# A change to a kernel

A Trainium2 kernel in Tile. Each change is traced through the code before it is run; then its result is given, and at the end why.

## The inputs

From the reference program:

~~~python
D_MODEL = 1024
BATCH = 1
SEQ = 256
DEPTH = 1
DEC_BATCH = 1
DEC_SEQ = 2048
PAST_LEN = 128
GLA_HEADS = 4
GLA_WIDTH = D_MODEL // 2
GLA_DV = GLA_WIDTH // GLA_HEADS
GLA_DK = GLA_DV // 2
GLA_KWIDTH = GLA_HEADS * GLA_DK
GLA_GATE_RANK = 16
GLA_GATE_TAU = 16.0
GLA_CHUNK = 64
SGU_HEADS = 4
SGU_WIDTH = D_MODEL // 4
SGU_HEAD_DIM = SGU_WIDTH // SGU_HEADS
SGU_CHUNK = 128
POOL_WINDOWS = (2, 4, 8, 16)
POOL_GROUPS = len(POOL_WINDOWS)
POOL_WIDTH = D_MODEL // 4
POOL_GROUP_DIM = POOL_WIDTH // POOL_GROUPS
MIX_WIDTH = GLA_WIDTH + SGU_WIDTH + POOL_WIDTH
D_FF = ((8 * D_MODEL // 3 + 127) // 128) * 128
EPS = 1e-6
IN_PARTS = (GLA_KWIDTH, GLA_KWIDTH, GLA_WIDTH, GLA_WIDTH, 2 * GLA_GATE_RANK,
            SGU_WIDTH, SGU_WIDTH, POOL_WIDTH)
IN_WIDTH = sum(IN_PARTS)
IN_SPLITS = tuple(int(s) for s in np.cumsum(IN_PARTS)[:-1])
kernel_name = "hybrid_gla_sgu_pool_encoder"
_first_inputs = setup_inputs
_narrow_inputs = setup_inputs
~~~

The reference program's inputs, by name, type and shape:

~~~text
x_prompt: float32 [1, 256, 1024]
x_sample: float32 [1, 2048, 1024]
norm1_g: float32 [1, 1024]
w_in: float32 [1, 1024, 2336]
gla_gate_w2: float32 [1, 2, 16, 256]
gla_gate_b: float32 [1, 2, 256]
gla_norm_g: float32 [1, 512]
sgu_ln_g: float32 [1, 256]
sgu_ln_b: float32 [1, 256]
sgu_w: float32 [1, 4, 128, 128]
sgu_b: float32 [1, 4, 128]
pool_w: float32 [1, 4, 64, 64]
pool_scale: float32 [1, 256]
w_o: float32 [1, 1024, 1024]
norm2_g: float32 [1, 1024]
w_ffn_in: float32 [1, 1024, 5632]
conv_w: float32 [1, 3, 2816]
conv_b: float32 [1, 2816]
w_ffn_out: float32 [1, 2816, 1024]
norm_f: float32 [1024]
~~~

## The kernel

This version passes the check below. Parts that the changes do not touch are left out, as marked.

~~~python
import heapq
from contextlib import ExitStack
import numpy as np
import concourse.bass as bass
import concourse.tile as tile
from concourse import mybir
from concourse._compat import with_exitstack
F32 = mybir.dt.float32
F32R = mybir.dt.float32r
U8 = mybir.dt.uint8
AF = mybir.ActivationFunctionType
ALU = mybir.AluOpType
PSUM = bass.MemoryType.PSUM
DRAM = bass.MemoryType.DRAM
P = 128
D = 1024
KD = D // P
S_SAMPLE = 2048
S_PROMPT = 256
T = S_SAMPLE + S_PROMPT
NT = T // P
DFF = 2816
NJ = DFF // P
EPS = 1e-6
W1C = 1312
W2C = 1024
NRAW = 4
NAO = 10
NSR = 3
NT1 = 7
NX = 8
AB = dict(acc=2, sq=1, hh=2, rb=1)
HG = 4
FG = 4
GD0 = (1, 2, 2, 2, 2, 2)
GD1 = (2, 2, 2, 3, 2, 2)
GD2 = (1, 1, 1, 1, 1, 1)
HP = (5, 3, 3, 3)
MAN = ("DVE", "Activation", "Pool", "SP")
G1 = (0, 512, 896, 1312)
PARTS = (4, 3, 3, 4, 4, 4)
NU = max(PARTS)
CW = 292
C_ID = 0
C_TF = 128
C_TB = 256
C_MF = 384
C_MB = 512
C_CI = 640
C_IW = 642
C_EL = 644
C_ER = 660
C_N = 676
V_G1 = 0
V_SO = 8
V_G2 = 16
V_NF = 24
V_SB = 32
V_CW = 36
V_CB = V_CW + 3 * NJ
V_N = V_CB + NJ
CH = 288
BLOCKS = [
# ... lines 64 to 67 left out
SUPERS = [(12, 4), (8, 4), (16, 2), (4, 4), (0, 4)]
class Pipe:
    def __init__(self):
        self.pos, self.n, self.heap = 0, 0, []
    def add(self, gen, delay=0):
        self.n += 1
        heapq.heappush(self.heap, (self.pos + delay, self.n, gen))
    def step(self):
        at, n, gen = heapq.heappop(self.heap)
        try:
            d = next(gen)
        except StopIteration:
            return
        heapq.heappush(self.heap, (max(at, self.pos) + d, n, gen))
    def tick(self):
        self.pos += 1
        while self.heap and self.heap[0][0] <= self.pos:
            self.step()
    def flush(self):
        while self.heap:
            self.step()
@with_exitstack
def trunk(ctx: ExitStack, tc: tile.TileContext, xT, wa, wb, gw2, gb, rows, wsT, plw, wo, w1, w2, vec, cst, yT):
    nc = tc.nc
    V, SC, GP, TE, SY = nc.vector, nc.scalar, nc.gpsimd, nc.tensor, nc.sync
    const = ctx.enter_context(tc.tile_pool(name="const", bufs=1))
    rawp = ctx.enter_context(tc.tile_pool(name="rawp", bufs=NRAW, side="right"))
    psp = ctx.enter_context(tc.tile_pool(name="psp", bufs=1, space=PSUM))
    dr = ctx.enter_context(tc.tile_pool(name="dr", bufs=1, space=DRAM))
    ctx.enter_context(tc.manual_schedule(engines={mybir.EngineType.PE}))
    def ps(name):
        return psp.tile([P, 512], F32, tag="ps", name=name, bufs=5)
    def pmt(name):
        return psp.tile([P, 512], F32, tag="pm", name=name, bufs=3)
    def rawt(name):
        return rawp.tile([P, 1024], F32, tag="raw", name=name)
    d_q = [dr.tile([P, 512], F32, name=f"dq{i}") for i in range(NT)]
    d_o = [dr.tile([P, 512], F32, name=f"do{i}") for i in range(NT)]
    d_e = [dr.tile([P, 512], F32, name=f"de{i}") for i in range(NT)]
    d_c = [dr.tile([P, 2, 2, P], F32, name=f"dc{i}") for i in range(NT)]
    d_w = [dr.tile([P, KD, P], F32, name=f"dw{c}") for c in range(KD)]
    d_x = {s: dr.tile([P, KD, n * P], F32, name=f"dx{s}") for s, n in SUPERS}
    d_h = {s: dr.tile([P, KD, n * P], F32, name=f"dh{s}") for s, n in SUPERS}
    cs = const.tile([P, C_N], F32, name="cs")
    vc = const.tile([P, V_N], F32, name="vc")
    ident = cs[:, C_ID:C_ID + P]
    tri = const.tile([P, 2, P], F32R, name="tri")
    msk = const.tile([P, 2, P], U8, name="msk")
    ones = const.tile([P, P], F32, name="ones")
    V.memset(ones, 1.0)
    mhalf = const.tile([P, 8], F32, name="mhalf")
    V.memset(mhalf, -0.5)
    rr = const.tile([P, NT], F32, name="rr")
    rh = const.tile([P, NT], F32, name="rh")
    cc = const.tile([P, NT, 4], F32, name="cc")
    r2 = const.tile([P, NT], F32, name="r2")
    def split(hi, lo, src, scale=None, eng=None):
        if scale is None:
            SC.activation(hi, src, AF.Copy)
            (eng or V).tensor_tensor(out=lo, in0=src, in1=hi.bitcast(F32), op=ALU.subtract)
        else:
            SC.activation(hi, src, AF.Copy, scale=scale)
            V.scalar_tensor_tensor(out=lo, in0=src, scalar=scale, in1=hi.bitcast(F32),
                                   op0=ALU.mult, op1=ALU.subtract)
    def mm3(out, lh, ll, rhs_h, rhs_l, first, last):
        TE.matmul(out, lh, rhs_h, start=first, stop=False)
        TE.matmul(out, lh, rhs_l, start=False, stop=False)
        TE.matmul(out, ll, rhs_h, start=False, stop=last)
    h4 = lambda t_: t_.rearrange("p (h d) -> p h d", h=4)
    v4 = lambda t_: t_.rearrange("p (h e d) -> p h e d", h=4, e=2)
    pipe, hpipe, hjobs = Pipe(), Pipe(), []
    SC.preload_act_table_set("natural_log_exp_and_others")
    pre = {}
    def pool(name, bufs, side=None):
        return tc.alloc_tile_pool(name=name, bufs=bufs, side=side, reuse_waits="tile")
    xpool = pool("xpool", 2)
    if True:
# ... lines 145 to 148 left out
        wh = [wp.tile([P, 2, W1C], F32R, name=f"wk{k}") for k in range(KD)]
        XW = 16 + P
        PAD = 8
        xs, post = {}, {}
        def load1(i):
            xt = xpool.tile([P, KD, P], F32, tag="xt", name="xt")
            SY.dma_start(out=xt, in_=xT[i])
            xs[i] = [xt]
        def prep1(i):
            xt = xs[i][0]
            xh = xpool.tile([P, KD, P], F32R, tag="xh", name="xh")
            xl = xpool.tile([P, KD, P], F32R, tag="xl", name="xl")
            split(xh, xl, xt)
            sq = sp.tile([P, KD, P], F32, tag="sq", name="sq", bufs=1)
            SC.activation(sq, xt, AF.Square)
            GP.tensor_tensor(out=sq[:, 0:4], in0=sq[:, 0:4], in1=sq[:, 4:8], op=ALU.add)
            GP.tensor_tensor(out=sq[:, 0:2], in0=sq[:, 0:2], in1=sq[:, 2:4], op=ALU.add)
            GP.tensor_tensor(out=sq[:, 0], in0=sq[:, 0], in1=sq[:, 1], op=ALU.add)
            xs[i] = (xh, xl, sq)
        load1(0)
        SY.dma_start(out=vc, in_=vec)
        HW1 = W1C // 2
        for k in range(KD):
            for a in range(2):
                raw = rawt("rawa")
                SY.dma_start(out=raw[:, 0:HW1], in_=wa[k][:, a * HW1:(a + 1) * HW1])
                split(wh[k][:, 0, a * HW1:(a + 1) * HW1], wh[k][:, 1, a * HW1:(a + 1) * HW1], raw[:, 0:HW1],
                      vc[:, V_G1 + k:V_G1 + k + 1])
            if k == 0:
                prep1(0)
                load1(1)
            if k == 1:
                prep1(1)
        SY.dma_start(out=cs, in_=cst)
        V.tensor_copy(tri[:, 0, :], cs[:, C_TF:C_TF + P])
        V.tensor_copy(tri[:, 1, :], cs[:, C_TB:C_TB + P])
# ... lines 185 to 189 left out
        SY.dma_start(out=zr[96:98, 0:512], in_=gb)
        zw = sp.tile([98, 512], F32R, name="zw", bufs=1)
        SC.activation(zw, zr[:, 0:512], AF.Copy)
        V.tensor_tensor(out=zw[32:64], in0=zr[32:64, 0:512], in1=zw[32:64].bitcast(F32), op=ALU.subtract)
        zl = sp.tile([98, 512], F32R, tag="qd", name="zl", bufs=1)
        V.tensor_tensor(out=zl[96:98], in0=zr[96:98, 0:512], in1=zw[96:98].bitcast(F32), op=ALU.subtract)
        SY.dma_start(out=zw[97:98].bitcast(F32), in_=zl[97:98].bitcast(F32))
        pw = sp.tile([P, 2, P], F32, name="pw", bufs=1)
        SY.dma_start(out=pw, in_=plw)
        NZ = 2
        af = [sp.tile([P, 512], F32, name=f"af{i}", bufs=1) for i in range(NZ)]
        ab = [sp.tile([P, 512], F32, name=f"ab{i}", bufs=1) for i in range(NZ)]
        for t_ in af + ab:
            GP.memset(t_, 0.0)
        lrs = [sp.tile([98, P], F32R, name=f"lrs{i}", bufs=1) for i in range(NZ)]
        for t_ in lrs:
            GP.memset(t_[96:98].bitcast(F32), 1.0)
        def stat1(i):
            pss = ps("pss")
            TE.matmul(pss[:, 0:1], xs[i][2][:, 0], ones[:, 0:1], start=True, stop=True)
            ms = sp.tile([P, 1], F32, tag="ms", name="ms")
            V.tensor_scalar(out=ms, in0=pss[:, 0:1], scalar1=1.0 / D, scalar2=EPS, op0=ALU.mult, op1=ALU.add)
            GP.tensor_tensor(out=rr[:, i:i + 1], in0=ms, in1=mhalf[:, 0:1], op=ALU.pow)
            GP.tensor_scalar(out=rh[:, i:i + 1], in0=rr[:, i:i + 1], scalar1=0.5, scalar2=None, op0=ALU.mult)
        def evac1(i, p1, pm, g):
            c0, c1 = G1[g], G1[g + 1]
            SC.activation(p1[:, c0:c1], pm[g][:, 0:c1 - c0], AF.Copy, scale=rr[:, i:i + 1])
        def main1(tiles):
            p1 = {i: sp.tile([P, W1C], F32, tag="p1", name="p1", bufs=3) for i in tiles}
            pm = {i: [(ps if n else pmt)(f"pm{g}") for g in range(3)] for n, i in enumerate(tiles)}
            def mm(i, k, g):
                xh, xl, _ = xs[i]
                c0, c1 = G1[g], G1[g + 1]
                mm3(pm[i][g][:, 0:c1 - c0], xh[:, k], xl[:, k], wh[k][:, 0, c0:c1], wh[k][:, 1, c0:c1], k == 0, k == KD - 1)
                pipe.tick()
# ... lines 225 to 247 left out
        def post1(i, p1):
# ... lines 249 to 253 left out
            lr3 = sp.tile([P, 3, 32], F32, tag="lr3", name="lr3", bufs=1)
# ... lines 255 to 262 left out
            xp = sp.tile([P, 2, 2 * PAD + P], F32, tag="xp", name="xp", bufs=3)
# ... lines 264 to 267 left out
            e1 = sp.tile([P, 512], F32, tag="e1", name="e1", bufs=1)
# ... lines 269 to 271 left out
            la = sp.tile([P, 512], F32, tag="la", name="la", bufs=1)
            V.scalar_tensor_tensor(out=la, in0=pz, scalar=0.0, in1=e1, op0=ALU.min, op1=ALU.subtract)
            lah = sp.tile([P, 512], F32R, tag="lah", name="lah", bufs=1)
            lal = sp.tile([P, 512], F32R, tag="lal", name="lal", bufs=1)
# ... lines 276 to 297 left out
            qd = sp.tile([P, 512], F32, tag="qd", name="qd", bufs=1)
            kd = sp.tile([P, 512], F32, tag="kd", name="kd", bufs=1)
            SC.activation(qd, pg, AF.Exp)
            SC.activation(kd, pg, AF.Exp, scale=-1.0)
            ee = sp.tile([P, 4, 2], F32, tag="ee", name="ee")
# ... lines 303 to 316 left out
            qT = sp.tile([P, 512], F32, tag="qT", name="qT")
            kT = sp.tile([P, 512], F32, tag="kT", name="kT", bufs=1)
# ... lines 319 to 325 left out
            if not last_of:
                nx = sp.tile([P, 512], F32, tag="sx", name="sx")
# ... lines 328 to 346 left out
            at = sp.tile([P, 512], F32, tag="at", name="at", bufs=1)
# ... lines 348 to 352 left out
            os_ = sp.tile([P, 512], F32, tag="os", name="os", bufs=1)
            SC.activation(os_, po, AF.Copy)
            GP.dma_start(out=d_o[i], in_=os_)
        def pool_tile(i, xp, first, last):
            W = 2 * PAD + P
            s2 = sp.tile([P, 2, W], F32, tag="s2", name="s2", bufs=1)
            s4 = sp.tile([P, 2, W], F32, tag="s4", name="s4", bufs=1)
            s8 = sp.tile([P, W], F32, tag="s8", name="s8", bufs=1)
            s16 = sp.tile([P, W], F32, tag="s16", name="s16", bufs=1)
# ... lines 362 to 365 left out
            dd = sp.tile([P, 2, P], F32, tag="dd", name="dd", bufs=1)
# ... lines 367 to 376 left out
            co = sp.tile([P, 2, 2, P], F32R, tag="co", name="co", bufs=1)
# ... lines 378 to 408 left out
    if True:
# ... lines 410 to 413 left out
        wh = [wp.tile([P, 2, W2C], F32R, name=f"vk{k}") for k in range(KD)]
        ws = wp.tile([P, 4, P], F32, name="ws")
        rw = wp.tile([P, 512], F32, name="rw")
        xs, ld = {}, {}
        ready = pipe.pos + 34
        def hold(d):
            return max(d, ready - pipe.pos)
        def load2(i):
            xt = xpool.tile([P, KD, P], F32, tag="xt", name="xt2")
            SY.dma_start(out=xt, in_=xT[i])
            first_of, last_of = i in (0, 16), i in (15, 17)
            sl = sp2.tile([P, 512], F32, tag="sl", name="sl", bufs=3)
# ... lines 426 to 433 left out
            qT = sp2.tile([P, 512], F32, tag="qT", name="qT2")
            SY.dma_start(out=qT, in_=d_q[i])
            oi = sp2.tile([P, 512], F32, tag="oi", name="oi")
            SY.dma_start(out=oi, in_=d_o[i])
            xh = xpool.tile([P, KD, P], F32R, tag="xh", name="xh2")
            xl = xpool.tile([P, KD, P], F32R, tag="xl", name="xl2")
# ... lines 440 to 448 left out
        def gla2(i, box):
# ... lines 450 to 454 left out
            sq = sp2.tile([P, 512], F32, tag="sq", name="sq2", bufs=1)
            SC.activation(sq, oi, AF.Square)
            so = sp2.tile([P, 4], F32, tag="so", name="so")
# ... lines 458 to 464 left out
        def sgu2(i, pm, get, t0):
            uv = sp2.tile([P, 512], F32, tag="uv", name="uv")
            SC.activation(uv, pm, AF.Gelu_apprx_tanh, scale=rr[:, i:i + 1])
            bs = sp2.tile([P, 8], F32, tag="bs", name="bs")
            V.bn_stats(out=bs[:, 0:6], in_=uv[:, 256:512])
            mv = sp2.tile([P, 2], F32, tag="mv", name="mv")
# ... lines 471 to 473 left out
            vn = sp2.tile([P, 256], F32, tag="vn", name="vn")
# ... lines 475 to 492 left out
        def gate2(i, pm, box, get, t0):
            oi, so = ld[i][2], box["so"]
            th = sp2.tile([P, 512], F32, tag="th", name="th")
# ... lines 496 to 506 left out
        def pool2(i, get, t0):
            mh, ml = get()
            SY.dma_start(out=mh[:, 6:8, t0:t0 + P].bitcast(F32), in_=d_c[i][:, 0])
            SY.dma_start(out=ml[:, 6:8, t0:t0 + P].bitcast(F32), in_=d_c[i][:, 1])
            return
            yield
        def main2(i, n, get, t0):
            pipe.add(pool2(i, get, t0), hold(6))
            xh, xl = xs[i]
            box = {}
            pipe.add(gla2(i, box), 2)
            pm = [pmt(f"qm{g}") for g in range(2)]
            def mm(k, g):
                mm3(pm[g], xh[:, k], xl[:, k], wh[k][:, 0, g * 512:(g + 1) * 512], wh[k][:, 1, g * 512:(g + 1) * 512],
                    k == 0, k == KD - 1)
                hpipe.tick()
                pipe.tick()
            if n == 0:
                for k in range(KD):
                    for g in (1, 0):
                        mm(k, g)
                pipe.add(sgu2(i, pm[1], get, t0))
            else:
                for k in range(KD):
                    mm(k, 1)
                pipe.add(sgu2(i, pm[1], get, t0))
                for k in range(KD):
                    mm(k, 0)
            pipe.add(gate2(i, pm[0], box, get, t0))
        def wo_load(c):
            raws = []
            for a in range(2):
                rv = box2["acc"].tile([P, 4, P], F32, tag="wr", name="wr", bufs=2)
                SY.dma_start(out=rv, in_=d_w[c][:, 4 * a:4 * a + 4])
                raws.append(rv)
            oh = box2["o"].tile([P, KD, P], F32R, tag="oh", name="oh")
            ol = box2["o"].tile([P, KD, P], F32R, tag="ol", name="ol")
            return raws, oh, ol
        def wo_split(w, a):
            raws, oh, ol = w
            split(oh[:, 4 * a:4 * a + 4], ol[:, 4 * a:4 * a + 4], raws[a])
        def xr_load(s, m, c):
            xr = box2["o"].tile([P, 4, P], F32, tag="xr", name="xr")
            SY.dma_start(out=xr[:, 0:m], in_=xT[s:s + m, :, c].rearrange("i p t -> p i t"))
            return xr
        def stat2(s, m, acc, alloc):
            pn = ps("pn2")
            for q in range(m):
                o = q % 2 * P
                TE.matmul(pn[:, q:q + 1], acc[q // 2][:, o:o + P], ones[:, 0:1], start=True, stop=True)
            V.tensor_scalar(out=r2[:, s:s + m], in0=pn[:, 0:m], scalar1=1.0 / D, scalar2=EPS, op0=ALU.mult, op1=ALU.add)
            GP.tensor_tensor(out=r2[:, s:s + m], in0=r2[:, s:s + m], in1=mhalf[:, 0:m], op=ALU.pow)
            hjobs.append((s, m, alloc))
            if len(hjobs) == 1:
                hpipe.add(hmake())
            return
            yield
        def hmake():
            while hjobs:
                s, m, alloc = hjobs[0]
                for o in range(0, m * P, 256):
                    rb = alloc("rb")
                    for q in range(2):
                        i = s + o // P + q
                        SC.activation(rb[:, q * P:(q + 1) * P], ident, AF.Copy, scale=r2[:, i:i + 1])
                    yield 4
                    pr = ps("pr2")
                    TE.matmul(pr[:, 0:256], ones, rb[:, 0:256], start=True, stop=True)
                    SC.activation(rb[:, 0:256], pr[:, 0:256], AF.Copy)
                    last = None
                    for c in range(KD + 1):
                        if c < KD:
                            h = alloc("hh")
                            SY.dma_start(out=h[:, 0:256], in_=d_x[s][:, c, o:o + 256])
                        if c:
                            V.scalar_tensor_tensor(out=last[:, 0:256], in0=last[:, 0:256], scalar=vc[:, V_G2 + c - 1:V_G2 + c],
                                                   in1=rb[:, 0:256], op0=ALU.mult, op1=ALU.mult)
                            SY.dma_start(out=d_h[s][:, c - 1, o:o + 256], in_=last[:, 0:256])
                        last = h
                        yield HG
                hjobs.pop(0)
        def out2(s, m, get, between=None):
            mh, ml = get()
            n = m * P
            width = 256
            alloc = atmp if between else lambda name: box2["acc"].tile([P, 256], F32, tag=name, name=name, bufs=AB[name])
            acc = [alloc("acc") for _ in range(0, n, width)]
            nxt = wo_load(0), xr_load(s, m, 0)
            for a in range(2):
                wo_split(nxt[0], a)
            for c in range(KD):
                (_, oh, ol), xr = nxt
                if c + 1 < KD:
                    nxt = wo_load(c + 1), xr_load(s, m, c + 1)
                pw_ = pmt("pw")
                for k in range(KD):
                    mm3(pw_[:, 0:n], oh[:, k], ol[:, k], mh[:, k, 0:n], ml[:, k, 0:n], k == 0, k == KD - 1)
                    if c + 1 < KD and k in (3, 5):
                        wo_split(nxt[0], k // 2 - 1)
                    hpipe.tick()
                    if between is not None:
                        pipe.tick()
                xf = xr.rearrange("p a t -> p (a t)")[:, 0:n]
                V.tensor_tensor(out=xf, in0=pw_[:, 0:n], in1=xf, op=ALU.add)
                GP.dma_start(out=d_x[s][:, c], in_=xf)
                for a, o in zip(acc, range(0, n, width)):
                    w = min(width, n - o)
                    if c == 0:
                        SC.activation(a[:, 0:w], xf[:, o:o + w], AF.Square)
                    else:
                        sq = alloc("sq")
                        SC.activation(sq[:, 0:w], xf[:, o:o + w], AF.Square)
                        GP.tensor_tensor(out=a[:, 0:w], in0=a[:, 0:w], in1=sq[:, 0:w], op=ALU.add)
            pipe.add(stat2(s, m, acc, alloc), 12)
        box2 = {}
        def getter(s):
            def get():
                if "o" not in box2:
                    s1p.release()
                    box2["acc"] = pool("accp", 2, "right")
                    box2["o"] = pool("s2o", 2, "right")
                if s not in box2:
                    box2[s] = tuple(box2["o"].tile([P, KD, 512], F32R, tag=f"m{a}", name=f"m{a}", bufs=1) for a in "hl")
                return box2[s]
            return get
        seq = [(s, m, i) for s, m in SUPERS for i in reversed(range(s, s + m))]
        load2(seq[0][2])
        for k in range(KD):
            if k not in pre:
                pre[k] = rawt("rawb")
                SY.dma_start(out=pre[k], in_=wb[k])
            split(wh[k][:, 0], wh[k][:, 1], pre[k], vc[:, V_G1 + k:V_G1 + k + 1])
        SY.dma_start(out=ws, in_=wsT)
        SY.dma_start(out=rw, in_=rows.partition_broadcast(P))
        due = None
        for n, (s, m, i) in enumerate(seq):
            if i == s + m - 1:
                get = getter(s)
            if n + 1 < len(seq):
                load2(seq[n + 1][2])
            main2(i, n, get, (i - s) * P)
            if due is not None:
                out2(*due)
                due = None
            if i == s:
                due = (s, m, get)
        pipe.flush()
        s2p.release()
        w2p.release()
        xpool.release()
    with tc.manual_schedule(engines={getattr(mybir.EngineType, n) for n in MAN}):
        fb = pool("fb", 1)
        ft = pool("ft", 1)
        fa = pool("fa", 1)
        def tmp(name):
            return fu.tile([P, CW], F32, tag="t", name=name, bufs=NT1)
        def xtmp(name):
            return ft.tile([P, CW], F32, tag="x", name=name, bufs=NX)
        def atmp(name):
            if name in ("acc", "rb"):
                return ft.tile([P, CW], F32, tag="ac", name=name, bufs=2)
            return ft.tile([P, CW], F32, tag="sq", name=name, bufs=2)
        def begin(gen):
            pipe.add(gen, next(gen))
        def cols_of(segs):
            col, out = 0, []
            for (base, S, s0, n) in segs:
                out.append((col, base, S, s0 - 1, s0 + n + 1))
                col += n + 2
            return col, out
        def load_cols(dst, segs, ks, src):
            for (col, base, S, lo, hi) in cols_of(segs)[1]:
                if lo < 0:
                    zero(dst[:, :, col:col + 1])
                if hi > S:
                    zero(dst[:, :, col + hi - 1 - lo:col + hi - lo])
                for s, m in SUPERS:
                    a, e = max(lo, s * P - base, 0), min(hi, (s + m) * P - base, S)
                    if a < e:
                        o = base - s * P
                        SY.dma_start(out=dst[:, :, col + a - lo:col + e - lo], in_=src[s][:, ks, o + a:o + e])
        def zero(ap):
            GP.memset(ap, 0.0)
        def hprep(blk, box):
            w = max(cols_of(segs)[0] for segs in blk)
            xs = {}
            def fetch(kk):
                for q, segs in enumerate(blk):
                    n = cols_of(segs)[0]
                    for a in range(2):
                        t = xtmp("xs").rearrange("p (k n) -> p k n", k=1)
                        if n < w:
                            zero(t[:, :, n:w])
                        load_cols(t, segs, slice(kk + 4 * a, kk + 4 * a + 1), d_h)
                        xs[kk, a, q] = t[:, 0, 0:w]
            B = {n: fb.tile([P, 2, 4, CW], F32R, tag=n, name=n) for n in ("B11", "T2", "T1", "T3", "B21", "T4", "B22")}
            box["B"], box["w"] = B, w
            fetch(0)
            yield 4
            fetch(1)
            yield box["wait"]
            def put(n, kk, src, eng=None):
                split(B[n][:, 0, kk, 0:w], B[n][:, 1, kk, 0:w], src, eng=eng)
            for kk in range(4):
                if 1 <= kk < 3:
                    fetch(kk + 1)
                h = {(a, q): xs.pop((kk, a, q)) for q in range(2) for a in range(2)}
                put("B11", kk, h[0, 0])
                V.tensor_tensor(out=h[0, 0], in0=h[0, 1], in1=h[0, 0], op=ALU.subtract)
                GP.tensor_tensor(out=h[0, 1], in0=h[1, 1], in1=h[0, 1], op=ALU.subtract)
                put("B22", kk, h[1, 1])
                GP.tensor_tensor(out=h[1, 1], in0=h[1, 1], in1=h[0, 0], op=ALU.subtract)
                put("B21", kk, h[1, 0])
                GP.tensor_tensor(out=h[1, 0], in0=h[1, 0], in1=h[1, 1], op=ALU.subtract)
                yield HP[0]
                put("T1", kk, h[0, 0])
                put("T3", kk, h[0, 1], GP)
                yield HP[1]
                put("T2", kk, h[1, 1], GP)
                yield HP[2]
                put("T4", kk, h[1, 0], GP)
                yield HP[3]
        fw = {}
        rw1 = {}
        def loadw1(i):
            j = i % NJ
            ra, ru = rawt("rawa").rearrange("p (k n) -> p k n", k=KD), rawt("rawu").rearrange("p (k n) -> p k n", k=KD)
            SY.dma_start(out=ra, in_=w1[j][:, 0])
            SY.dma_start(out=ru, in_=w1[j][:, 1])
            rw1[i] = ra, ru
        def comb(out, a, b, o):
            if out is None:
                out = fa.tile([P, 4, P], F32, tag="sr", name="sr", bufs=NSR)
            GP.tensor_tensor(out=out, in0=a, in1=b, op=o)
            return out
        def operands():
            total = len(BLOCKS) * NJ
            def s1_of(i):
                ru = rw1[i][1]
                return comb(None, ru[:, 0:4], ru[:, 4:8], ALU.add)
            s1 = s1_of(0)
            s2 = comb(None, s1, rw1[0][0][:, 0:4], ALU.subtract)
            for i in range(total):
                ra, ru = rw1.pop(i)
                A = fw[i] = {}
                def op(n, src, eng=None):
                    A[n] = fa.tile([P, 2, 4, P], F32R, tag="ao", name=n, bufs=NAO)
                    split(A[n][:, 0], A[n][:, 1], src, eng=eng)
                op("A11", ra[:, 0:4])
                yield
                op("S2", s2)
                s3 = comb(None, ra[:, 0:4], ru[:, 0:4], ALU.subtract)
                yield
                op("S1", s1, GP)
                yield
                op("S3", s3, GP)
                yield
                op("A12", ra[:, 4:8])
                s4 = comb(s2, ra[:, 4:8], s2, ALU.subtract)
                yield
                op("A22", ru[:, 4:8])
                if i + 1 < total:
                    s1 = s1_of(i + 1)
                yield
                op("S4", s4, GP)
                if i + 1 < total:
                    s2 = comb(None, s1, rw1[i + 1][0][:, 0:4], ALU.subtract)
                if i + 2 < total:
                    loadw1(i + 2)
                yield
        ops = operands()
        def astep(n=1):
            for _ in range(n):
                next(ops, None)
        def lead(n, d):
            for _ in range(n):
                astep()
                yield d
        def ffn1(i, j, box, us):
            A, B, w = fw.pop(i), box["B"], box["w"]
            no = w - 2
            def prod(bank, a, b, start):
                for kk in range(4):
                    st = start and kk == 0
                    o, ah, al, bh, bl = bank[:, 0:w], A[a][:, 0, kk], A[a][:, 1, kk], B[b][:, 0, kk, 0:w], B[b][:, 1, kk, 0:w]
                    TE.matmul(o, ah, bh, start=st, stop=False, skip_group_check=True)
                    TE.matmul(o, ah, bl, start=False, stop=False, skip_group_check=True)
                    TE.matmul(o, al, bh, start=False, stop=kk == 3, skip_group_check=True)
                    if kk == 0:
                        astep()
                    pipe.tick()
                    hpipe.tick()
            def add(out, a, b):
                V.tensor_tensor(out=out, in0=a, in1=b, op=ALU.add)
            cw = lambda e: vc[:, V_CW + e * NJ + j:V_CW + e * NJ + j + 1]
            out = us[j] = []
            def gate(a, up, d):
                yield d[0]
                t0 = tmp("t0")[:, 0:no]
                SC.activation(t0, a[:, 1:1 + no], AF.Identity, scale=cw(1), bias=vc[:, V_CB + j:V_CB + j + 1])
                yield d[1]
                V.scalar_tensor_tensor(out=t0, in0=a[:, 0:no], scalar=cw(0), in1=t0, op0=ALU.mult, op1=ALU.add)
                V.scalar_tensor_tensor(out=t0, in0=a[:, 2:2 + no], scalar=cw(2), in1=t0, op0=ALU.mult, op1=ALU.add)
                yield d[2]
                SC.activation(t0, t0, AF.Silu)
                yield d[3]
                V.tensor_tensor(out=t0, in0=t0, in1=up[:, 1:1 + no], op=ALU.mult)
                yield d[4]
                uh = fu.tile([P, CW - 2], F32R, tag="uh", name="uh", bufs=2 * NU + 2)
                ul = fu.tile([P, CW - 2], F32R, tag="ul", name="ul", bufs=2 * NU + 2)
                SC.activation(uh[:, 0:no], t0, AF.Copy)
                yield d[5]
                V.tensor_tensor(out=ul[:, 0:no], in0=t0, in1=uh[:, 0:no].bitcast(F32), op=ALU.subtract)
                out.append((uh, ul))
            pA, pB, pC = ps("fA")[:, 0:CW], ps("fB")[:, 0:CW], pmt("fC")[:, 0:CW]
            e1, e6, u3 = tmp("e1")[:, 0:w], tmp("e6")[:, 0:w], tmp("u3")[:, 0:w]
            prod(pA, "A11", "B11", True)
            SC.activation(e1, pA[:, 0:w], AF.Copy)
            prod(pB, "S2", "T2", True)
            add(e6, pB[:, 0:w], e1)
            prod(pC, "S1", "T1", True)
            prod(pB, "S3", "T3", False)
            add(u3, pB[:, 0:w], e1)
            add(u3, pC[:, 0:w], u3)
            prod(pA, "A12", "B21", False)
            begin(gate(pA, e1, GD0))
            prod(pB, "A22", "T4", False)
            add(e1, pB[:, 0:w], e1)
            prod(pC, "S4", "B22", False)
            add(e6, pC[:, 0:w], e6)
            begin(gate(e6, u3, GD2 if j == NJ - 1 else GD1))
        gr, gw = {}, {}
        def loadw2(job):
            j0, n, c, t = job
            gr[job] = fu.tile([P, NU, P], F32, tag="rg", name="rg", bufs=2)[:, 0:n]
            SY.dma_start(out=gr[job], in_=w2[c][:, j0:j0 + n])
        def prepw2(job):
            rv, n = gr.pop(job), job[1]
            gh = fu.tile([P, NU, P], F32R, tag="gh", name="gh", bufs=2)
            gl = fu.tile([P, NU, P], F32R, tag="gl", name="gl", bufs=2)
            split(gh[:, 0:n], gl[:, 0:n], rv)
            gw[job] = gh, gl
        def before(jobs):
            yield 1
            loadw2(jobs[0])
            yield 3
            loadw2(jobs[1])
            yield 8
            prepw2(jobs[0])
        def ffn2(jobs, t, sel, xs, us, no):
            j0, n, c, _ = jobs[t]
            gh, gl = gw.pop(jobs[t])
            at = 0
            for q in sel:
                x2 = xs[q]
                py = pmt("py")
                for k in range(n):
                    uh, ul = us[j0 + k][q]
                    mm3(py[:, 0:no], gh[:, k], gl[:, k], uh[:, 0:no], ul[:, 0:no], k == 0, k == n - 1)
                    if at == 0 and t + 1 < len(jobs):
                        prepw2(jobs[t + 1])
                    if at == 2 and t + 2 < len(jobs):
                        loadw2(jobs[t + 2])
                    at += 1
                    pipe.tick()
                V.tensor_tensor(out=x2[:, c, 1:1 + no], in0=py[:, 0:no], in1=x2[:, c, 1:1 + no], op=ALU.add)
        def load2f(segs, q, w):
            x2 = fu.tile([P, KD, CW], F32, tag=f"x2{q}", name="x2")
            n = cols_of(segs)[0]
            if n < w:
                zero(x2[:, :, n:w])
            load_cols(x2, segs, slice(0, KD), d_x)
            return x2
        def finish(blk, q, xs, no, wait, gap=0, nxt=None):
            x2 = xs[q]
            acc = atmp("acc")[:, 0:no]
            SC.activation(acc, x2[:, 0, 1:1 + no], AF.Square)
            for k in range(1, KD):
                if gap:
                    yield gap
                s = atmp("sq")[:, 0:no]
                SC.activation(s, x2[:, k, 1:1 + no], AF.Square)
                V.tensor_tensor(out=acc, in0=acc, in1=s, op=ALU.add)
            yield wait
            starts = list(range(0, no - P + 1, P)) + [no - P]
            pn = ps("pn")
            nb = len(starts)
            for b, c0 in enumerate(starts):
                TE.matmul(pn[:, b:b + 1], acc[:, c0:c0 + P], ones[:, 0:1], start=True, stop=True)
            r = ft.tile([P, 4], F32, tag="rt", name="rt", bufs=2)
            V.tensor_scalar(out=r[:, 0:nb], in0=pn[:, 0:nb], scalar1=1.0 / D, scalar2=EPS, op0=ALU.mult, op1=ALU.add)
            GP.tensor_tensor(out=r[:, 0:nb], in0=r[:, 0:nb], in1=mhalf[:, 0:nb], op=ALU.pow)
            dg = acc
            for b, c0 in enumerate(starts):
                n = min(P, no - b * P)
                SC.activation(dg[:, b * P:b * P + n], ident[:, P - n:P], AF.Copy, scale=r[:, b:b + 1])
            yield 16 if gap else 8
            pr = ps("pr")
            TE.matmul(pr[:, 0:no], ones, dg[:, 0:no], start=True, stop=True)
            if gap:
                SC.activation(acc, pr[:, 0:no], AF.Copy)
                pr = acc
            for k in range(KD):
                if gap:
                    yield gap
                V.scalar_tensor_tensor(out=x2[:, k, 1:1 + no], in0=x2[:, k, 1:1 + no], scalar=vc[:, V_NF + k:V_NF + k + 1],
                                       in1=pr[:, 0:no], op0=ALU.mult, op1=ALU.mult)
                if k % 4 == 3:
                    for (col, base, S, lo, hi) in cols_of(blk[q])[1]:
                        SY.dma_start(out=yT[:, k - 3:k + 1, base + lo + 1:base + hi - 1], in_=x2[:, k - 3:k + 1, col + 1:col + hi - lo - 1])
            if nxt is not None:
                yield 8
                nxt()
        starts = [sum(PARTS[:q]) for q in range(len(PARTS))]
        box = {"wait": 8}
        loadw1(0)
        loadw1(1)
        pipe.add(hprep(BLOCKS[0], box), 1)
        pipe.add(lead(NAO - 1, 5), 8)
        out2(*due, between=pipe)
        hpipe.flush()
        box2["o"].release()
        box2["acc"].release()
        fu = pool("fu", 1)
        xs = {q: load2f(segs, q, box["w"]) for q, segs in enumerate(BLOCKS[0])}
        for bi, blk in enumerate(BLOCKS):
            final = bi == len(BLOCKS) - 1
            us = {}
            todo = list(range(NJ))
            no = box["w"] - 2
            nbox = {"wait": 30}
            for q, n in enumerate(PARTS):
                j0 = starts[q]
                lastq = q == len(PARTS) - 1
                sels = [(c, (0, 1)) for c in range(KD)]
                if lastq and final:
                    sels = [(c, (0, 1)) for c in range(2)] + [(c, (e,)) for e in (0, 1) for c in range(2, KD)]
                jobs = [(j0, n, c, t) for t, (c, _) in enumerate(sels)]
                while todo and todo[0] < min(j0 + n + 1, NJ):
                    j = todo.pop(0)
                    if j == NJ - 1 and not final:
                        pipe.add(hprep(BLOCKS[bi + 1], nbox))
                    if j == min(j0 + n, NJ - 1):
                        pipe.add(before(jobs))
                    ffn1(bi * NJ + j, j, box, us)
                for t, (c, sel) in enumerate(sels):
                    ffn2(jobs, t, sel, xs, us, no)
                    if lastq and final and c == KD - 1:
                        pipe.add(finish(blk, sel[0], xs, no, 8))
            if final:
                pipe.flush()
            else:
                nx = {}
                for q in range(2):
                    def nxt(q=q, nx=nx, segs=BLOCKS[bi + 1][q], w=nbox["w"]):
                        nx[q] = load2f(segs, q, w)
                    pipe.add(finish(blk, q, xs, no, 10, FG, nxt), 2 + 28 * q)
                xs, box = nx, nbox
        for p_ in (fu, fa, ft, fb):
            p_.release()
def _consts():
    c = np.zeros((P, C_N), np.float32)
    t = np.arange(P)
    c[:, C_ID:C_ID + P] = np.eye(P)
    s, i = t[:, None], t[None, :]
    c[:, C_TF:C_TF + P] = (1.0 * ((i >= 64) & (s >= 64) & (s <= i)) - 1.0 * ((i < 64) & (s > i) & (s < 64))) / 16.0
    c[:, C_TB:C_TB + P] = (1.0 * ((i < 64) & (s >= i) & (s < 64)) - 1.0 * ((i >= 64) & (s >= 64) & (s < i))) / 16.0
# ... lines 974 to 989 left out
def kernel(**inputs):
# ... lines 991 to 1024 left out
    args = [nc.dram_tensor(f"in_{n}", a.shape, mybir.dt.from_np(a.dtype), kind="ExternalInput").ap() for n, a in arrays.items()]
    y = nc.dram_tensor("out_y", (P, KD, T), F32, kind="ExternalOutput").ap()
# ... lines 1027 to 1034 left out
~~~

## The check

Each version is built for the chip and then run in the instruction-level simulator with its race detector on. The run must end, and the outputs must be finite and agree with the reference within bounds. A version can fail by a data race, a semaphore race, a deadlock, NaN or inf, wrong values, a read of memory that it has not written, or a refusal by the build. The simulator fills memory that was never written with NaN and refuses most reads of bytes that still belong to an earlier tile. Tile gives a tile its slot at its first write; tiles of one tag take their slots in the order in which the code first writes them, while other ready work may be reordered; a deadlock over slots is found when the kernel is built.

## Change 1, to the kernel above

~~~diff
--- before.py
+++ after.py
@@ -32,9 +32,10 @@
 AB = dict(acc=2, sq=1, hh=2, rb=1)
 HG = 4
 FG = 4
-GD0 = (1, 2, 2, 2, 2, 2)
-GD1 = (2, 2, 2, 3, 2, 2)
-GD2 = (1, 1, 1, 1, 1, 1)
+GD0 = (2, 2, 2, 5, 2, 2)
+GF0 = (1, 2, 2, 4, 1, 1)
+GD1 = (2, 2, 2, 2, 2, 2)
+GF1 = (1, 1, 1, 2, 1, 1)
 HP = (5, 3, 3, 3)
 MAN = ("DVE", "Activation", "Pool", "SP")
 G1 = (0, 512, 896, 1312)
@@ -135,7 +136,7 @@
         TE.matmul(out, ll, rhs_h, start=False, stop=last)
     h4 = lambda t_: t_.rearrange("p (h d) -> p h d", h=4)
     v4 = lambda t_: t_.rearrange("p (h e d) -> p h e d", h=4, e=2)
-    pipe, hpipe, hjobs = Pipe(), Pipe(), []
+    pipe, hpipe, hjobs = Pipe(), Pipe(), ([], [])
     SC.preload_act_table_set("natural_log_exp_and_others")
     pre = {}
     def pool(name, bufs, side=None):
@@ -556,14 +557,16 @@
                 TE.matmul(pn[:, q:q + 1], acc[q // 2][:, o:o + P], ones[:, 0:1], start=True, stop=True)
             V.tensor_scalar(out=r2[:, s:s + m], in0=pn[:, 0:m], scalar1=1.0 / D, scalar2=EPS, op0=ALU.mult, op1=ALU.add)
             GP.tensor_tensor(out=r2[:, s:s + m], in0=r2[:, s:s + m], in1=mhalf[:, 0:m], op=ALU.pow)
-            hjobs.append((s, m, alloc))
-            if len(hjobs) == 1:
-                hpipe.add(hmake())
+            late = s < 8
+            jobs = hjobs[late]
+            jobs.append((s, m))
+            if not late and len(jobs) == 1:
+                hpipe.add(hmake(jobs, alloc))
             return
             yield
-        def hmake():
-            while hjobs:
-                s, m, alloc = hjobs[0]
+        def hmake(jobs, alloc):
+            while jobs:
+                s, m = jobs[0]
                 for o in range(0, m * P, 256):
                     rb = alloc("rb")
                     for q in range(2):
@@ -573,18 +576,22 @@
                     pr = ps("pr2")
                     TE.matmul(pr[:, 0:256], ones, rb[:, 0:256], start=True, stop=True)
                     SC.activation(rb[:, 0:256], pr[:, 0:256], AF.Copy)
-                    last = None
+                    h = {}
                     for c in range(KD + 1):
                         if c < KD:
-                            h = alloc("hh")
-                            SY.dma_start(out=h[:, 0:256], in_=d_x[s][:, c, o:o + 256])
+                            h[c] = alloc("hh")[:, 0:256]
+                            SY.dma_start(out=h[c], in_=d_x[s][:, c, o:o + 256])
                         if c:
-                            V.scalar_tensor_tensor(out=last[:, 0:256], in0=last[:, 0:256], scalar=vc[:, V_G2 + c - 1:V_G2 + c],
+                            V.scalar_tensor_tensor(out=h[c - 1], in0=h[c - 1], scalar=vc[:, V_G2 + c - 1:V_G2 + c],
                                                    in1=rb[:, 0:256], op0=ALU.mult, op1=ALU.mult)
-                            SY.dma_start(out=d_h[s][:, c - 1, o:o + 256], in_=last[:, 0:256])
-                        last = h
+                            yield 2
+                            SY.dma_start(out=d_h[s][:, c - 1, o:o + 256], in_=h.pop(c - 1))
                         yield HG
-                hjobs.pop(0)
+                jobs.pop(0)
+        def store(dst, src):
+            SY.dma_start(out=dst, in_=src)
+            return
+            yield
         def out2(s, m, get, between=None):
             mh, ml = get()
             n = m * P
@@ -603,12 +610,13 @@
                     mm3(pw_[:, 0:n], oh[:, k], ol[:, k], mh[:, k, 0:n], ml[:, k, 0:n], k == 0, k == KD - 1)
                     if c + 1 < KD and k in (3, 5):
                         wo_split(nxt[0], k // 2 - 1)
-                    hpipe.tick()
-                    if between is not None:
-                        pipe.tick()
+                    (pipe if between else hpipe).tick()
                 xf = xr.rearrange("p a t -> p (a t)")[:, 0:n]
                 V.tensor_tensor(out=xf, in0=pw_[:, 0:n], in1=xf, op=ALU.add)
-                GP.dma_start(out=d_x[s][:, c], in_=xf)
+                if between:
+                    pipe.add(store(d_x[s][:, c], xf), 3)
+                else:
+                    GP.dma_start(out=d_x[s][:, c], in_=xf)
                 for a, o in zip(acc, range(0, n, width)):
                     w = min(width, n - o)
                     if c == 0:
@@ -616,7 +624,7 @@
                     else:
                         sq = alloc("sq")
                         SC.activation(sq[:, 0:w], xf[:, o:o + w], AF.Square)
-                        GP.tensor_tensor(out=a[:, 0:w], in0=a[:, 0:w], in1=sq[:, 0:w], op=ALU.add)
+                        (V if between else GP).tensor_tensor(out=a[:, 0:w], in0=a[:, 0:w], in1=sq[:, 0:w], op=ALU.add)
             pipe.add(stat2(s, m, acc, alloc), 12)
         box2 = {}
         def getter(s):
@@ -665,6 +673,8 @@
         def atmp(name):
             if name in ("acc", "rb"):
                 return ft.tile([P, CW], F32, tag="ac", name=name, bufs=2)
+            if name == "hh":
+                return xtmp(name)
             return ft.tile([P, CW], F32, tag="sq", name=name, bufs=2)
         def begin(gen):
             pipe.add(gen, next(gen))
@@ -699,7 +709,7 @@
                             zero(t[:, :, n:w])
                         load_cols(t, segs, slice(kk + 4 * a, kk + 4 * a + 1), d_h)
                         xs[kk, a, q] = t[:, 0, 0:w]
-            B = {n: fb.tile([P, 2, 4, CW], F32R, tag=n, name=n) for n in ("B11", "T2", "T1", "T3", "B21", "T4", "B22")}
+            B = {n: fb.tile([P, 2, 4, CW], F32R, tag=n, name=n) for n in ("B11", "T2", "T1", "T3", "B21", "B22", "T4")}
             box["B"], box["w"] = B, w
             fetch(0)
             yield 4
@@ -764,11 +774,11 @@
                 op("A12", ra[:, 4:8])
                 s4 = comb(s2, ra[:, 4:8], s2, ALU.subtract)
                 yield
-                op("A22", ru[:, 4:8])
+                op("S4", s4, GP)
                 if i + 1 < total:
                     s1 = s1_of(i + 1)
                 yield
-                op("S4", s4, GP)
+                op("A22", ru[:, 4:8])
                 if i + 1 < total:
                     s2 = comb(None, s1, rw1[i + 1][0][:, 0:4], ALU.subtract)
                 if i + 2 < total:
@@ -799,8 +809,9 @@
             def add(out, a, b):
                 V.tensor_tensor(out=out, in0=a, in1=b, op=ALU.add)
             cw = lambda e: vc[:, V_CW + e * NJ + j:V_CW + e * NJ + j + 1]
-            out = us[j] = []
-            def gate(a, up, d):
+            out = us[j] = {}
+            fast = j == NJ - 1
+            def gate(q, a, up, d):
                 yield d[0]
                 t0 = tmp("t0")[:, 0:no]
                 SC.activation(t0, a[:, 1:1 + no], AF.Identity, scale=cw(1), bias=vc[:, V_CB + j:V_CB + j + 1])
@@ -817,24 +828,24 @@
                 SC.activation(uh[:, 0:no], t0, AF.Copy)
                 yield d[5]
                 V.tensor_tensor(out=ul[:, 0:no], in0=t0, in1=uh[:, 0:no].bitcast(F32), op=ALU.subtract)
-                out.append((uh, ul))
-            pA, pB, pC = ps("fA")[:, 0:CW], ps("fB")[:, 0:CW], pmt("fC")[:, 0:CW]
+                out[q] = uh, ul
+            pA, pB, pC, pD = ps("fA")[:, 0:w], ps("fB")[:, 0:w], pmt("fC")[:, 0:w], ps("fD")[:, 0:w]
             e1, e6, u3 = tmp("e1")[:, 0:w], tmp("e6")[:, 0:w], tmp("u3")[:, 0:w]
             prod(pA, "A11", "B11", True)
-            SC.activation(e1, pA[:, 0:w], AF.Copy)
+            SC.activation(e1, pA, AF.Copy)
             prod(pB, "S2", "T2", True)
-            add(e6, pB[:, 0:w], e1)
+            add(e6, pB, e1)
             prod(pC, "S1", "T1", True)
-            prod(pB, "S3", "T3", False)
-            add(u3, pB[:, 0:w], e1)
-            add(u3, pC[:, 0:w], u3)
+            add(u3, pC, e6)
+            prod(pD, "S3", "T3", True)
+            add(u3, pD, u3)
             prod(pA, "A12", "B21", False)
-            begin(gate(pA, e1, GD0))
-            prod(pB, "A22", "T4", False)
-            add(e1, pB[:, 0:w], e1)
+            begin(gate(0, pA, e6, GF0 if fast else GD0))
             prod(pC, "S4", "B22", False)
-            add(e6, pC[:, 0:w], e6)
-            begin(gate(e6, u3, GD2 if j == NJ - 1 else GD1))
+            add(e1, pC, e6)
+            begin(gate(1, e1, u3, GF1 if fast else GD1))
+            prod(pD, "A22", "T4", False)
+            add(e6, pD, e6)
         gr, gw = {}, {}
         def loadw2(job):
             j0, n, c, t = job
@@ -912,6 +923,8 @@
                 V.scalar_tensor_tensor(out=x2[:, k, 1:1 + no], in0=x2[:, k, 1:1 + no], scalar=vc[:, V_NF + k:V_NF + k + 1],
                                        in1=pr[:, 0:no], op0=ALU.mult, op1=ALU.mult)
                 if k % 4 == 3:
+                    if gap:
+                        yield 2
                     for (col, base, S, lo, hi) in cols_of(blk[q])[1]:
                         SY.dma_start(out=yT[:, k - 3:k + 1, base + lo + 1:base + hi - 1], in_=x2[:, k - 3:k + 1, col + 1:col + hi - lo - 1])
             if nxt is not None:
@@ -923,8 +936,9 @@
         loadw1(1)
         pipe.add(hprep(BLOCKS[0], box), 1)
         pipe.add(lead(NAO - 1, 5), 8)
+        hpipe.flush()
         out2(*due, between=pipe)
-        hpipe.flush()
+        hpipe.add(hmake(hjobs[1], atmp), 30)
         box2["o"].release()
         box2["acc"].release()
         fu = pool("fu", 1)
~~~

### Trace

1. The diff, hunk by hunk.
 - Gate delay tuples: GD0 and GD1 are changed, GF0 and GF1 are new, GD2 is removed.
 - `hjobs` becomes two lists. `stat2` picks one by `late = s < 8`, and `hmake(jobs, alloc)` is started from there only for early jobs.
 - `hmake`: a dict of `h` tiles (tag hh), with `yield 2` before the d_h store.
 - New generator `store`, which issues an SY DMA.
 - `out2`: ticks one pipe per k. With `between`, the d_x store becomes `pipe.add(store(...), 3)`, reading the xr tile, and the acc add moves to V.
 - `atmp("hh")` takes tag x of `ft`.
 - B tile dict order, and the operand order S4 before A22.
 - `ffn1`: `us[j]` is a dict, there is a fourth PSUM tile pD, and the combinations are regrouped.
 - `finish`: `yield 2` before the yT store.
 - `hpipe.flush()` moves ahead of the last `out2`, and `hpipe.add(hmake(hjobs[1], atmp), 30)` follows it.

2. Does the regrouped algebra give the same four results?
 - e1 = A11·B11, and e6 = S2·T2 + e1.
 - `add(u3, pC, e6)` then `add(u3, pD, u3)` gives e1 + S2T2 + S1T1 + S3T3, the old u3.
 - pA = A11B11 + A12B21, as before.
 - `add(e1, pC, e6)` gives S1T1 + S4B22 + S2T2 + A11B11, the old e6.
 - `add(e6, pD, e6)` gives S3T3 + A22T4 + S2T2 + A11B11, the old e1.
 - `gate(0, pA, e6)` and `gate(1, e1, u3)` pair them as before. Values agree.

3. Does gate 0 read e6 before its last add? Let p0 be the pipe position after prod A12.
 - GD0 puts the multiply at p0+2+2+2+5 = p0+11, and GF0 puts it at p0+9.
 - The last add follows two prods of 4 ticks, at p0+8. Both reads come later.
 - For j = 21, `out[0]` is set at p0+11. In `ffn2`, t = 0, q = 0, the k = 3 lookup comes after three ticks, also at p0+11, and the tick runs the generator before the lookup. It closes with no margin.
 - Gate 1 ends at p0+4+7 = p0+11, before its first lookup at p0+12.

4. PSUM and tag t.
 - pA, pB and pD use tag ps (5 slots), pC uses pm (3). Besides them, pn2, pn, pr or pr2 takes one ps slot. The count fits.
 - pD starts with `start` True on its first matmul, and the A22 prod accumulates on bits that are still set. The Trainium skill's PSUM page says a matmul without `first_mm` adds where the bit is set, which is what is wanted here.
 - Tag t (7): e1, e6, u3 and two t0 make 5. At the next e1 write (28+4 ticks on), only the two t0 remain live. Fits.

5. Operand order. `op` now makes A11, S2, S1, S3, A12, S4, A22, and the prods consume in that order.
 - `lead` runs 9 steps. Prod 1 makes the 10th operand, and prod 2 makes the 11th, in the slot of A11, whose prod is complete in code.
 - `loadw1(i + 2)` follows `op("A22", ru[:, 4:8])`, the last reader of ru, so the raw slots have their readers ahead of the new write.
 - Tag sr: s4 is read by op S4 before `s2` of i+1 is first written. Closed.

6. `hmake` early: at `h[c] = alloc("hh")`, h[c-1] is live and h[c-2] was stored before `yield HG`. Two slots, AB hh=2. The suspicion that `yield 2` keeps three alive fails, because the store precedes the next alloc.

7. `hmake` late: each half takes 4 + 4 + 8·6 = 56 ticks, so four halves take 224 after 30.
 - The block 0 ffn1 calls before j = 21 give 21·28 = 588 hpipe ticks, so d_h for s<8 is finished before `hprep(BLOCKS[1])`.
 - Tag x (8): block 0's hprep ends at about tick 66 of pipe, of which 64 fall in `out2`, so it is over before hpipe tick 30 of ffn1. No overlap.
 - `stat2` for (0,4) runs at 12, before 30. BLOCKS is left out, so which supers block 0 reads is not printed. No finding is rested on it.

8. The delayed store in `out2`, with `between=pipe`, s=0, m=4, n=512. The lines: `xr = box2["o"].tile([P, 4, P], F32, tag="xr", name="xr")`, with the pool made by `pool("s2o", 2, "right")`. No bufs override, so xr has two slots. By hand:
 - Before the loop: `xr_load(s, m, 0)` writes xr0 into slot A.
 - c = 0, top: `nxt = wo_load(c + 1), xr_load(s, m, c + 1)` writes xr1 into slot B. Eight ticks follow, then V adds into xf (a view of xr0), and `pipe.add(store(d_x[s][:, c], xf), 3)` queues the store of xr0. Nothing is issued to SY yet. The squares on SC read xf.
 - c = 1, top: `xr_load(s, m, 2)` issues `SY.dma_start(out=xr[:, 0:m], ...)`, the first write of xr2. Slot A holds xr0 with its store still unissued, and slot B holds xr1, which the end of c = 1 has yet to read.
 - c = 1, k = 0, 1, 2: the third tick reaches pos+3, and `store` issues `SY.dma_start(out=dst, in_=src)` on xr0.

9. Could something put the store ahead of the load? No tick lies between the `pipe.add` at the end of c = 0 and the xr_load at the top of c = 1, since only the `for a, o` loop stands there. Could the scheduler swap them? The call `out2(*due, between=pipe)` stands inside `tc.manual_schedule(engines={... for n in MAN})`, and MAN includes "SP". Both DMAs are on SY, so their order is the code's.

10. The cycle: the load of xr2 waits until xr0 or xr1 is released.
 - xr0 is released only after all its accessors, the store among them, and that store stands behind the load on the same queue.
 - xr1 is released after the V add and store of c = 1, which come later still, and that store is behind the same load.
 - Neither slot can come free. The old line, `GP.dma_start(out=d_x[s][:, c], in_=xf)`, was issued at the end of c, ahead of the next load and on another queue, so no such cycle existed.

11. Remaining places. The acc add on V uses SBUF fp32 operands and is legal. Acc (tag ac, 2) is read by stat2 at +12, before rb takes a slot at 30. The `yield 2` in `finish` delays the yT store. For k = 7, `nxt` comes 8 ticks after it, so the x2 slot's last reader still precedes the new x2 write. The last store (c = 7) lands in ffn1's ticks, after `box2["o"].release()` is written. That is a further doubtful point, but it is behind the first one.

12. Weighing: the algebra, gate timing, PSUM slots and the late hmake close. The xr store is certain on every schedule: with two xr slots and SP in code order, the third xr tile waits on a store queued behind its own load. The build's slot allocation should find this cycle before any simulation. The forecast is a deadlock in the last `out2`, at the top of c = 1.

Verdict before the run: it deadlocks (chance of passing: 4 in 100).

### Result

The version deadlocked.

~~~text
DeadlockException: Deadlock detected!
Tile xr_8024 (needed by I-8025, InstDMACopy from kernel.py::551) is waiting for a slot of tag 'xr' (without tag= or offset=, a tile's tag is its name) of pool 's2o' (bufs=2); all of that tag's slots are held by xr_7934, xr_7946.
If the tiles on a line above must be live at the same time, raise bufs= for their tag or give some of them another tag.
  line 1041, in kernel: with tile.TileContext(nc) as tc:
~~~

## Trying a fix

Step 10 found this cycle: `xr_8024`, needed by load `I-8025`, waits while `xr_7934` and `xr_7946` hold both slots. The delayed store must precede that load. Step 11's last store, queued past `box2["o"].release()`, is the same slip and must be issued at once.

~~~diff
--- before.py
+++ after.py
@@ -605,5 +605,5 @@
                 (_, oh, ol), xr = nxt
                 if c + 1 < KD:
-                    nxt = wo_load(c + 1), xr_load(s, m, c + 1)
+                    nxt = wo_load(c + 1), None if between else xr_load(s, m, c + 1)
                 pw_ = pmt("pw")
                 for k in range(KD):
@@ -611,8 +611,10 @@
                     if c + 1 < KD and k in (3, 5):
                         wo_split(nxt[0], k // 2 - 1)
+                    if between and c + 1 < KD and k == 3:
+                        nxt = nxt[0], xr_load(s, m, c + 1)
                     (pipe if between else hpipe).tick()
                 xf = xr.rearrange("p a t -> p (a t)")[:, 0:n]
                 V.tensor_tensor(out=xf, in0=pw_[:, 0:n], in1=xf, op=ALU.add)
-                if between:
+                if between and c + 1 < KD:
                     pipe.add(store(d_x[s][:, c], xf), 3)
                 else:
~~~

The store of tile c - 1 fires at the tick of k = 2, and the load of c + 1 now follows at k = 3, so two slots suffice and no space is added. The last chunk goes through the Pool queue before the release. What remains is a fault hidden behind the deadlock, in the late `hmake` or the left-out `BLOCKS`; the trace and a recount of ticks show none, so a pass is likely. Chance of passing: 83 in 100.

The patched version passed the check.

The run confirms that `xr_load` under `k == 3` cures the fault; the patched version was not run on a chip. It gives up part of the load's lead and the deferral of the last store, whose hunk no run tested alone. "queued past" is inexact: `pipe.add` precedes the release, and only the issue falls after it. Nor is it shown to be "the same slip": no xr load waits for the store of c = 7, so it has no part in the reported deadlock. A third xr slot was another place, its space unshown.

## Why change 1 failed

A tile gets its slot at its first write, and the slot is free only after the last access of the earlier tile. SP is in MAN, so SY keeps code order and cannot move a written store ahead of the waiting load. Before the change, `GP.dma_start(out=d_x[s][:, c], in_=xf)` stood before the next load in the code and on another queue, so the early load was safe with two slots.

On a chip. The build stops while the instructions are being ordered, so no program exists and nothing reaches a chip.

The trace in hindsight. The forecast was right. Steps 8 to 10 decided it and hold.

Step 3 is false in "before its first lookup at p0+12". For j = 21 the gate 1 result is read at q = 1, k = 3, which is p0+8+4+3 = p0+15. The lookup at p0+12 is that of q = 1, k = 0, which reads j = 18. The conclusion holds.

Step 7 rightly left BLOCKS unjudged. Step 11's doubt about the c = 7 store after `box2["o"].release()` is not settled by these results: the first run stopped before it, and the patched version issues that store at once on GP.

To carry over. When a store is deferred through a tick pipe in a loop over a rotating tag, count at the next load's first write the tiles whose last access is not yet issued, and compare that number with the tag's slots. If all slots are held, check whether the access that would free one stands behind that load, on the same code-ordered queue or through anything else that it waits for.
